# A change to a kernel

A Trainium2 kernel in Tile. Each change is traced through the code before it is run; then its result is given, and at the end why.

## The inputs

From the reference program:

~~~python
D_MODEL = 1024
BATCH = 1
SEQ = 256
DEPTH = 1
D_MIX = D_MODEL
D_CONV = D_MIX // 2
CONV_GROUPS = 8
D_GLA = D_MIX - D_CONV
GLA_HEADS = 4
HEAD_V = D_GLA // GLA_HEADS
HEAD_K = HEAD_V // 2
D_GLA_K = GLA_HEADS * HEAD_K
GATE_RANK = 16
GATE_NORMALIZER = 16.0
CHUNK = 64
D_FF = 2816
CONV_WIDTH = 3
EPS = 1e-6
SPLIT_SIZES = (D_CONV, D_CONV, D_CONV,
               D_GLA_K, D_GLA_K, D_GLA, D_GLA,
               GATE_RANK, GATE_RANK)
D_IN = sum(SPLIT_SIZES)
QBLK = 128
P_DIM = 256
MLA_HEADS = 8
Q_LORA = 256
KV_LORA = 128
NOPE_D = 64
ROPE_D = 32
V_D = 64
ROPE_THETA = 10000.0
ML_HEADS = 4
ML_HD = 128
ML_W = ML_HEADS * ML_HD
CONV_K = 4
MIX_W = MLA_HEADS * V_D + ML_W
IN_W = Q_LORA + KV_LORA + ROPE_D + ML_W + ML_W + ML_HEADS + ML_HEADS
N_GROUPS = 4
EXPERTS_PER_GROUP = 8
N_EXPERTS = N_GROUPS * EXPERTS_PER_GROUP
TOP_K = 2
D_EXPERT = 256
MOE_BLK = 128
_drawn_inputs = setup_inputs
def setup_inputs(seed=0):
    out = dict(first_inputs(seed))
    for name, value in second_inputs(seed + 1).items():
        if name != "x":
            out[name + "_2"] = value
    return out
def setup_inputs(seed=0):
    import zlib
    import numpy as np
    out = dict(_drawn_inputs(seed))
    spreads = {}
    factors = {'gate_bias_fwd': 2.871,
     'gate_bias_bwd': 2.804,
     'q_norm_g_2': 8.0,
     'kv_norm_g_2': 7.984,
     'conv_b_2': 3.882,
     'b_igate_2': 64.0,
     'mh_norm_g_2': 13.791,
     'ml_skip_2': 24.863,
     'b_router_group_2': 64.0,
     'b_router_expert_2': 42.057,
     'norm_ple_g_2': 64.0,
     'norm_ffn_g_2': 6.189}
    for name, (base, spread) in spreads.items():
        noise = np.random.default_rng([zlib.crc32(name.encode()), seed]).standard_normal(out[name].shape)
        drawn = base * np.exp(spread * noise) if base else spread * noise
        out[name] = jnp.asarray(drawn.astype(out[name].dtype))
    for name, factor in factors.items():
        out[name] = (out[name] * factor).astype(out[name].dtype)
    return out
~~~

## The kernel

This version passes the check below. Parts that the changes do not touch are left out, as marked.

~~~python
import math
from contextlib import ExitStack
import numpy as np
import concourse.bass as bass
import concourse.tile as tile
from concourse import mybir
FT = mybir.dt.float32
FR = mybir.dt.float32r
BF = mybir.dt.bfloat16
I32 = mybir.dt.int32
U32 = mybir.dt.uint32
AF = mybir.ActivationFunctionType
OP = mybir.AluOpType
AX = mybir.AxisListType
PSUM = bass.MemoryType.PSUM
T = 256
D = 1024
KT = 8
FF = 22
EPS = 1e-6
LAG = 2
COLS = {}
def _col_layout():
    at = 0
# ... lines 25 to 51 left out
    def activation(self, out, in_, func, **kw):
        name = self.SETS.get(func)
        if name:
            self.table(name)
        i = self.eng.activation(out, in_, func, **kw)
        if name:
            if self.load is not None:
                self.order(i.ins, self.load)
            self.users.append(i.ins)
        return i
class Kern:
    def __init__(self, ctx, tc, I, out, dump=None):
        self.ctx, self.tc, self.I, self.out, self.dump = ctx, tc, I, out, dump
        self.nc = tc.nc
        self.V, self.A, self.PE, self.SP, self.G = self.nc.vector, Act(tc), self.nc.tensor, self.nc.sync, self.nc.gpsimd
    def col(self, name, i=0, rows=slice(None)):
        at, n = COLS[name]
        return self.cols[rows, at + i:at + i + 1]
    def copy_r(self, out, in_, scale=1.0):
        self.A.activation(out, in_, AF.Copy, scale=scale)
    def split(self, hl, src, scale=None):
        if scale is None:
            self.A.activation(hl[:, 0], src, AF.Copy)
            self.V.tensor_tensor(hl[:, 1], src, hl[:, 0].bitcast(FT), op=OP.subtract)
        else:
            self.A.activation(hl[:, 0], src, AF.Copy, scale=scale)
            self.V.scalar_tensor_tensor(hl[:, 1], src, scale, hl[:, 0].bitcast(FT), op0=OP.mult, op1=OP.subtract)
    def mm3(self, ps, wH, wL, xH, xL, first, last):
        mm = self.PE.matmul
        mm(ps, wH, xH, start=first, stop=False, skip_group_check=True)
        mm(ps, wH, xL, start=False, stop=False, skip_group_check=True)
        mm(ps, wL, xH, start=False, stop=last, skip_group_check=True)
    def mm(self, ps, lhsT, rhs, first=True, last=True):
        self.PE.matmul(ps, lhsT, rhs, start=first, stop=last, skip_group_check=True)
    def rsqrt(self, out, src):
        self.A.activation(out, src, AF.Ln, bias=self.epsc[:, 0:1])
        self.A.activation(out, out, AF.Exp, scale=-0.5)
    def acc(self, name="acc"):
        return self.pp.tile([128, 512], FT, name=name, tag="acc", bufs=4)
    def bank(self, name="mm"):
        return self.pp.tile([128, 512], FT, name=name, tag="mm", bufs=4)
# ... lines 93 to 102 left out
    def _load(self):
        j = self.n_load
        if j < len(self.pages):
            src, n = self.pages[j]
# ... lines 107 to 110 left out
    def _prep(self):
        u = self.n_prep
        pg, i = self.where[u]
        while pg not in self.raw_t:
            self._load()
        hl = self.wring.tile([128, 2, 1024], FR, name="hl", tag="hl", bufs=self.hl_bufs)
# ... lines 117 to 132 left out
    def strips(self, extra=None, bank=None):
        bank = bank or self.bank
        ps = [bank(), bank()]
# ... lines 136 to 154 left out
    def run(self):
        tc, nc, ctx = self.tc, self.nc, self.ctx
        self.const = ctx.enter_context(tc.tile_pool(name="const", bufs=1))
# ... lines 158 to 164 left out
        self.lp = ctx.enter_context(tc.tile_pool(name="long", bufs=1, reuse_waits="tile"))
        with tc.tile_pool(name="b1", bufs=1) as self.b1:
# ... lines 167 to 171 left out
        if self.dump in ("x1", "x2"):
# ... lines 173 to 177 left out
    def consts(self):
        nc, V, A, G = self.nc, self.V, self.A, self.G
        c = self.const
        jp = self.bm.tile([128, 128], I32, name="jp")
        G.iota(jp, pattern=[[1, 128]], base=0, channel_multiplier=-1)
        self.ident = c.tile([128, 128], FT, name="ident")
        V.tensor_scalar(self.ident, jp, 0, None, op0=OP.is_equal)
        self.ident1 = self.bm.tile([128, 128], FT, name="ident1")
        V.tensor_scalar(self.ident1, self.ident, 1.0, None, op0=OP.add)
        self.upper = c.tile([128, 128], I32, name="upper")
        V.tensor_scalar(self.upper, jp, 0, None, op0=OP.is_gt)
        self.ones = c.tile([128, 128], FT, name="ones")
        G.memset(self.ones, 1.0)
        self.onesh = c.tile([128, 128], FT, name="onesh")
        G.memset(self.onesh, 1.0 / 128)
    def mixer(self, bm_cm):
        nc, V, A, G, PE, SP = self.nc, self.V, self.A, self.G, self.PE, self.SP
        I, b1, c, bm = self.I, self.b1, self.const, self.bm
        mm, mm3, col = self.mm, self.mm3, self.col
# ... lines 197 to 214 left out
        xHL = self.lp.tile([128, 2, KT, T], FR, name="xHL", tag="hlA")
# ... lines 216 to 218 left out
        for kt in range(KT):
# ... lines 220 to 226 left out
        for kt in range(0, KT, 2):
# ... lines 228 to 241 left out
        for kt in range(KT):
# ... lines 243 to 250 left out
        V.scalar_tensor_tensor(q, pq, 0.125, rb_b2, op0=OP.mult, op1=OP.mult)
        V.tensor_tensor(k, pk, rb_b2, op=OP.mult)
        V.tensor_tensor(rb2, rb, rb, op=OP.mult)
# ... lines 254 to 262 left out
        for s in range(4):
            src = ppre[s // 2][:, (s % 2) * T:(s % 2 + 1) * T]
            A.activation(e[:, s], src, AF.Abs, bias=col("gate_bias", s))
            V.tensor_scalar(mn[:, s], src, col("gate_bias", s), 0.0, op0=OP.add, op1=OP.min)
        A.activation(e, e, AF.Exp, scale=-1.0)
        A.activation(e, e, AF.Ln, bias=self.epsc[:, 1:2])
# ... lines 269 to 274 left out
        for d, m in ((0, 63), (1, 64)):
            sl = cum[:, 2 * d:2 * d + 2]
# ... lines 277 to 281 left out
        A.activation(en, cmf, AF.Exp, scale=-1.0 / 16)
        A.activation(ep, cmf, AF.Exp, scale=1.0 / 16)
        A.activation(fac, fac, AF.Exp, scale=1.0 / 16)
# ... lines 285 to 289 left out
        for u in range(4):
            hl = self.take().rearrange("p a (k m) -> p a k m", k=2)
# ... lines 292 to 305 left out
        ps = [[self.acc() for r in range(2)] for d in range(2)]
        at = bm.tile([128, 2, 2, 2, 128], FT, name="at")
# ... lines 308 to 328 left out
        for g, pg in enumerate(self.strips()):
# ... lines 330 to 358 left out
        pc, pv_ = self.strips()
        gcr, u0 = cvt("gcr"), cvt("u")
        V.tensor_tensor(gcr, pc, rb2_b2, op=OP.mult)
        V.tensor_tensor(u0, pv_, gcr, op=OP.mult)
        po = [self.acc(), self.acc()]
# ... lines 364 to 366 left out
        for g in range(2):
# ... lines 368 to 374 left out
            sl = slice(2 * g, 2 * g + 2)
# ... lines 376 to 383 left out
        pb, pc = self.strips()
        conv_out(0, u0, pb)
        gcr, u1 = cvt("gcr"), cvt("u")
        V.tensor_tensor(gcr, pc, rb2_b2, op=OP.mult)
        pv_, pb = self.strips()
        V.tensor_tensor(u1, pv_, gcr, op=OP.mult)
        conv_out(2, u1, pb)
        acc = [self.acc() for _ in range(4)]
        order = (0, 1, 4, 5, 6, 7, 2, 3)
        for n, kt in enumerate(order[:6]):
# ... lines 394 to 397 left out
        xHL = self.lp.tile([128, 2, KT, T], FR, name="xHL2", tag="hlA")
# ... lines 399 to 402 left out
    def boundary(self, acc, xT, g_post, g_next, xHL):
        V, A, b1, mm, col = self.V, self.A, self.b1, self.mm, self.col
        sq = b1.tile([128, KT, T], FT, name="sqy", tag="w8", bufs=3)
        y = b1.tile([128, KT, T], FT, name="yg", tag="w8", bufs=3)
        ps = self.bank()
# ... lines 408 to 418 left out
        for b in range(4):
            sl = slice(2 * b, 2 * b + 2)
# ... lines 421 to 427 left out
        ps = self.bank()
        for kt in range(KT):
            self.mm(ps[:, 0:T], self.onesD, self.sq[:, kt], kt == 0, kt == KT - 1)
        self.rsqrt(out, ps[:, 0:T])
    def feed_forward(self):
        V, A, b1, mm, col, tc = self.V, self.A, self.b1, self.mm, self.col, self.tc
        ff_cm = tc.tile_pool(name="ff", bufs=1, reuse_waits="tile")
        ff = ff_cm.__enter__()
        self.b2c_cm = tc.tile_pool(name="b2c", bufs=1, side="right", reuse_waits="tile")
        self.b2c = self.b2c_cm.__enter__()
        r2 = b1.tile([128, T], FT, name="rn", tag="rp", bufs=2)
        acc = [self.acc() for _ in range(4)]
        NG = FF // 2
        aHL = {}
        for n in range(NG + 1):
            if n < NG:
                pg = self.strips()
# ... lines 445 to 449 left out
                for h in range(2):
                    V.tensor_tensor(w[:, 2 * h:2 * h + 2], pg[h], rb, op=OP.mult)
                    for s in range(2):
                        j = 2 * h + s
                        i = h * FF + 2 * n + s
                        A.activation(u[:, j], w[:, j], AF.Copy, scale=col("conv_ffn", 44 + i))
                        V.scalar_tensor_tensor(u[:, j, 1:], w[:, j, :-1], col("conv_ffn", i), u[:, j, 1:], op0=OP.mult,
                                               op1=OP.add)
                        V.scalar_tensor_tensor(u[:, j, :-1], w[:, j, 1:], col("conv_ffn", 88 + i), u[:, j, :-1],
# ... lines 459 to 462 left out
                aHL[n] = ff.tile([128, 2, 2, T], FR, name="aHL", tag="aHL", bufs=3)
                self.split(aHL[n], u[:, 2:4])
            if n:
                a = aHL.pop(n - 1)
                if n == NG:
                    self.rows_product(acc, [self.take(), self.take()], [a[:, :, 0], a[:, :, 1]], False, True)
                    self.pump()
                else:
                    for j in range(2):
                        self.rows_product(acc, [self.take()], [a[:, :, j]], n == 1 and j == 0, False)
                        self.pump()
            if n == 2:
                self.consts2(ff)
            if n == 4:
# ... lines 477 to 483 stand in the diff
        ff_cm.__exit__(None, None, None)
        if self.dump == "x2":
            self.SP.dma_start(self.out, self.x2T)
    def bcast_rows(self, ap, n, rows=128):
        return bass.AP(tensor=ap.tensor, offset=ap.offset, ap=[[0, rows], [1, n]])
    def consts2(self, ff):
        V, A, G, SP, c, b2c, I, col = self.V, self.A, self.G, self.SP, self.const, self.b2c, self.I, self.col
        self.w_m = b2c.tile([128, 3, 4, 128], FT, name="w_m")
        SP.dma_start(self.w_m, I["w_m"])
        self.wr = c.tile([128, KT, 36], FT, name="wr")
# ... lines 494 to 501 stand in the diff
        pi_ = ff.tile([128, T], I32, name="pos_i", tag="cv", bufs=3)
        G.dma_start(pi_[r], self.bcast_rows(I["pos"], T, 64))
        cs = self.cs = b2c.tile([128, T], FT, name="cs")
        G.memset(cs[0:64], 1.0)
        ang = ff.tile([128, T], FT, name="ang", tag="cv", bufs=3)
        kk = ff.tile([128, T], FT, name="kk", tag="cv", bufs=3)
        V.tensor_copy(ang[r], pi_[r])
        V.tensor_scalar(ang[r], ang[r], col("rope", 0, r), None, op0=OP.mult)
        V.tensor_scalar(kk[r], ang[r], 1.0 / (2 * math.pi), col("rope", 1, r), op0=OP.mult, op1=OP.add)
        V.tensor_scalar(kk[r], kk[r], 12582912.0, None, op0=OP.add)
# ... lines 512 to 514 left out
        V.tensor_scalar(ang[r], ang[r], col("rope", 2, r), 3.1415925, op0=OP.add, op1=OP.min)
        V.tensor_scalar(ang[r], ang[r], -3.1415925, None, op0=OP.max)
        A.activation(cs[r], ang[r], AF.Sin)
        V.tensor_scalar(cs[r], cs[r], col("rope", 3, r), None, op0=OP.mult)
        tri = self.tri = b2c.tile([128, 384], FT, name="tri")
        G.memset(tri, 0.0)
        for a0 in (0, 256):
            G.affine_select(out=tri[:, a0:a0 + 128], in_=tri[:, a0:a0 + 128], pattern=[[1, 128]], base=0,
                            channel_multiplier=-1, compare_op=OP.is_ge, fill=1e30)
        sel = self.sel = b2c.tile([128, 4, 128], FT, name="sel")
        G.memset(sel, 1.0)
        G.affine_select(out=sel, in_=sel, pattern=[[-1, 4], [0, 128]], base=-32, channel_multiplier=1,
                        compare_op=OP.is_equal, fill=0.0)
        rep = self.rep = b2c.tile([128, 64], FT, name="rep")
        for i in range(2):
            for j in range(2):
                V.tensor_copy(rep[64 + 32 * i:96 + 32 * i, 32 * j:32 * j + 32], self.ident[0:32, 0:32])
        mrow = self.mrow = b2c.tile([128, 128], BF, name="mrow")
        mcol = self.mcol = b2c.tile([128, 2, 512], BF, name="mcol")
        G.memset(mrow, 0.0)
        G.memset(mrow[0:1, 0:64], 1.0)
        G.memset(mcol, 0.0)
        G.memset(mcol[0:1, 0].rearrange("p (a k) -> p a k", a=4)[:, :, 64:128], -1e30)
        G.memset(mcol[0:1, 1].rearrange("p (a k) -> p a k", a=2)[:, :, 192:256], -1e30)
        self.rows = b2c.tile([128, 3, T], FT, name="rows")
        G.memset(self.rows, 0.0)
    def block2(self):
        tc, nc, c = self.tc, self.nc, self.const
        V, A, G, PE, SP, I = self.V, self.A, self.G, self.PE, self.SP, self.I
        mm, mm3, col = self.mm, self.mm3, self.col
        lp = self.lp
        b2_cm = tc.tile_pool(name="b2", bufs=1, reuse_waits="tile")
        b2 = b2_cm.__enter__()
        x2T, r3, cs = self.x2T, self.r3, self.cs
# ... lines 549 to 567 left out
        V.tensor_tensor(fz[g], pmi[g, 0], r3[g], op=OP.mult)
# ... lines 569 to 571 left out
        A.activation(fe[g], fz[g], AF.Abs, bias=col("gate_if", 1, g))
        A.activation(fe[g], fe[g], AF.Exp, scale=-1.0)
        A.activation(fe[g], fe[g], AF.Ln, bias=self.epsc[g, 1:2])
# ... lines 575 to 580 left out
        A.activation(rr, rr, AF.Exp, scale=-0.5)
# ... lines 582 to 588 left out
        V.tensor_tensor_scan(out=bb[g], data0=fz[g], data1=fe[g], initial=0.0, op0=OP.add, op1=OP.subtract)
        V.scalar_tensor_tensor(rows[g, 0], iz[g], col("gate_if", 0, g), bb[g], op0=OP.add, op1=OP.subtract)
        V.tensor_tensor_scan(out=rows[g, 1], data0=rows[g, 0], data1=rows[g, 0], initial=0.0, op0=OP.max, op1=OP.max)
        V.tensor_tensor(iz[g], bb[g], rows[g, 1], op=OP.add)
        A.activation(rows[g, 2], iz[g], AF.Exp, scale=-1.0)
# ... lines 594 to 600 left out
        for b, ps in enumerate(self.strips(bank=self.acc)):
# ... lines 602 to 608 left out
        for b, ps in enumerate(self.strips(bank=self.acc)):
            V.tensor_tensor(sz[:, 2 * b:2 * b + 2], ps, r3b, op=OP.mult)
        A.activation(sz, sz, AF.Silu)
        hl = self.take()
# ... lines 613 to 625 left out
        for u in range(2):
            hl = self.take().rearrange("p a (h k m) -> p a h k m", h=4, k=2)
# ... lines 628 to 639 left out
        def soft(t, h0):
            n = 4 if t == 0 else 2
            ks = 128 * (t + 1)
# ... lines 643 to 657 left out
        def attend(hp, p0, p1):
            po = self.acc()
# ... lines 660 to 716 left out
        def ml_out(hp):
# ... lines 718 to 755 left out
            for i in range(2):
                h = 2 * hp + i
                V.scalar_tensor_tensor(o[:, i], ps[:, i * T:(i + 1) * T], col("mh_norm", h), xc[:, h], op0=OP.mult,
                                       op1=OP.add)
            V.tensor_tensor(o, o, sz[:, 2 * hp:2 * hp + 2], op=OP.mult)
            self.split(yHL[:, :, 4 + 2 * hp:6 + 2 * hp], o)
# ... lines 762 to 777 left out
        self.ring = self.ctx.enter_context(tc.tile_pool(name="ring", bufs=1, reuse_waits="tile"))
        self.load_pages(2 + self.NR)
        acc = [[self.acc() for n in range(2)] for t in range(2)]
        for t in range(2):
            for kt in range(KT):
                mm(acc[t][kt // 4][:, (kt % 4) * 128:(kt % 4 + 1) * 128], x2T[:, kt, t * 128:(t + 1) * 128], self.ident,
                   kt % 4 == 0, False)
        for kts in [(kt,) for kt in range(5)] + [(5, 6, 7)]:
            hls = [self.take() for _ in kts]
            for t in range(2):
                ts = slice(t * 128, (t + 1) * 128)
                for n in range(2):
                    ns = slice(n * 512, (n + 1) * 512)
                    for hl, kt in zip(hls, kts):
                        mm3(acc[t][n], yHL[:, 0, kt, ts], yHL[:, 1, kt, ts], hl[:, 0, ns], hl[:, 1, ns], False,
                            kt == KT - 1)
            self.pump()
        self.x3_ps = acc
        self.b2c_cm.__exit__(None, None, None)
        self.wring_cm.__exit__(None, None, None)
        if self.dump == "x3":
            x3 = c.tile([128, 2, D], FT, name="x3", tag="c8")
            for t in range(2):
                for n in range(2):
                    V.tensor_copy(x3[:, t, n * 512:(n + 1) * 512], acc[t][n])
# ... lines 803 to 815 stand in the diff
                self.page2 = self.lp.tile([128, 2, 2048], dt, name="pg2", tag="hlB")
            t = self.page2[:, j]
            if dt != self.page2.dtype:
# ... lines 819 to 826 stand in the diff
    def load_pages(self, n):
        while self.todo and self.n_page < n:
            e, j = self.todo.pop(0)
            self.epages[e, j] = self.page(self.I["we"][3 * e + j])
    def rsqrt_col(self, pool, out, x, n):
        V = self.V
        yi = pool.tile([128, n], I32, name="rs_i", tag="rs_i", bufs=2)
        t = pool.tile([128, n], FT, name="rs_t", tag="rs_t", bufs=2)
        V.tensor_scalar(yi, x.bitcast(I32), 1, None, op0=OP.logical_shift_right)
        V.tensor_scalar(yi, yi, -1, 0x5f3759df, op0=OP.mult, op1=OP.add)
        y = yi.bitcast(FT)
        for i in range(3):
            V.tensor_tensor(t, y, y, op=OP.mult)
            V.scalar_tensor_tensor(t, t, -0.5, x, op0=OP.mult, op1=OP.mult)
            V.scalar_tensor_tensor(out, t, 1.5, y, op0=OP.add, op1=OP.mult)
            y = out
    def moe(self):
        tc, nc, c, lp = self.tc, self.nc, self.const, self.lp
        V, A, G, PE, SP, I = self.V, self.A, self.G, self.PE, self.SP, self.I
        mm, mm3, col = self.mm, self.mm3, self.col
        ctx = self.ctx
# ... lines 848 to 854 stand in the diff
        G.iota(ie, pattern=[[256, 32]], base=0, channel_multiplier=0, allow_small_or_imprecise_dtypes=True)
        ig = mp.tile([128, 16], FT, name="ig")
        G.iota(ig, pattern=[[512, 16]], base=0, channel_multiplier=0, allow_small_or_imprecise_dtypes=True)
        rev = mp.tile([128, 8], FT, name="rev")
        G.iota(rev, pattern=[[-1, 8]], base=8, channel_multiplier=0, allow_small_or_imprecise_dtypes=True)
        upb = mp.tile([128, 128], BF, name="upb")
        V.tensor_copy(upb, self.upper)
        onb = mp.tile([128, 128], BF, name="onb")
        V.memset(onb, 1.0)
        x3 = c.tile([128, 2, D], FT, name="x3", tag="c8")
        hr = lp.tile([128, 2, 2, D], FR, name="hr", tag="hlA")
        ss = mp.tile([128, 4], FT, name="ss")
        xt = mp.tile([128, 2, KT, 128], FT, name="x3T", tag="xg", bufs=2)
        lg = mp.tile([128, 2, 36], FT, name="lg")
        r4 = mp.tile([128, 2], FT, name="r4")
        for t in range(2):
            for n in range(2):
                ps = self.x3_ps[t][n]
                ns = slice(n * 512, (n + 1) * 512)
                V.tensor_copy(x3[:, t, ns], ps)
                sqj = mp.tile([128, 512], FT, name="sqj", tag="gh", bufs=2)
                A.activation(sqj, ps, AF.Square, accum_out=ss[:, 2 * t + n:2 * t + n + 1])
            s1 = ss[:, 2 * t:2 * t + 1]
            V.tensor_tensor(s1, s1, ss[:, 2 * t + 1:2 * t + 2], op=OP.add)
            V.tensor_scalar(s1, s1, 1.0 / D, EPS, op0=OP.mult, op1=OP.add)
            for n in range(2):
                pt = self.bank()
                for k in range(4):
                    kt = 4 * n + k
                    PE.transpose(pt[:, k * 128:(k + 1) * 128], x3[:, t, kt * 128:(kt + 1) * 128], self.ident)
                A.activation(xt[:, t, 4 * n:4 * n + 4], pt.rearrange("p (k m) -> p k m", k=4), AF.Copy)
            A.activation(hr[:, 0, t], x3[:, t], AF.Copy)
            (V, G)[t].tensor_tensor(hr[:, 1, t], x3[:, t], hr[:, 0, t].bitcast(FT), op=OP.subtract)
            self.rsqrt_col(mp, r4[:, t:t + 1], s1, 1)
            pr = self.bank()
            for kt in range(KT):
                mm(pr[:, 0:36], xt[:, t, kt], self.wr[:, kt], kt == 0, kt == KT - 1)
            V.scalar_tensor_tensor(lg[:, t], pr[:, 0:36], r4[:, t:t + 1], self.br, op0=OP.mult, op1=OP.add)
        def first_max(src, n, name):
            m = mp.tile([128, 2], FT, name=name + "m")
            V.tensor_reduce(m, src, axis=AX.X, op=OP.max)
            eq = mp.tile([128, 2, n], FT, name=name + "e")
            V.tensor_tensor(eq, src, m[:, :, None].to_broadcast([128, 2, n]), op=OP.is_equal)
            V.tensor_tensor(eq, eq, rev[:, None, 0:n].to_broadcast([128, 2, n]), op=OP.mult)
            k = mp.tile([128, 2], FT, name=name + "k")
# ... lines 900 to 905 stand in the diff
        V.tensor_tensor(gd, gl, gm[:, :, None].to_broadcast([128, 2, 4]), op=OP.subtract)
        A.activation(gd, gd, AF.Exp)
        es = mp.tile([128, 2, 4, 8], FT, name="es")
        V.tensor_tensor(es, lg[:, :, 0:32].rearrange("p t (g e) -> p t g e", g=4),
                        go[:, :, :, None].to_broadcast([128, 2, 4, 8]), op=OP.mult)
# ... lines 911 to 917 left out
        for n, o in enumerate((o1, o2)):
# ... lines 919 to 921 left out
            oh.append(t_.rearrange("p t g e -> p t (g e)"))
        V.tensor_tensor(pk, oh[0], oh[1], op=OP.add)
        prk = self.bank()
# ... lines 925 to 931 left out
        mxi = mp.tile([128, 1], I32, name="mxi")
        V.tensor_copy(mxi, mxc)
        cw = mp.tile([128, 5, 2], FT, name="cw")
        p2 = mp.tile([128, 2], FT, name="p2")
        gs = mp.tile([128, 2], FT, name="gs")
        V.tensor_tensor(p2, m2, m1, op=OP.subtract)
        A.activation(p2, p2, AF.Exp)
        V.tensor_reduce(gs, gd, axis=AX.X, op=OP.add)
        V.scalar_tensor_tensor(gs, p2, 1.0, gs, op0=OP.add, op1=OP.mult)
        V.reciprocal(cw[:, 2], gs)
        V.tensor_tensor(cw[:, 3], cw[:, 2], p2, op=OP.mult)
        rk = mp.tile([128, 2, 32], FT, name="rk")
        V.tensor_tensor(rk, prk[:, 0:64].rearrange("p (t e) -> p t e", t=2), ie[:, None].to_broadcast([128, 2, 32]),
                        op=OP.add)
        for n in range(2):
            V.tensor_tensor(oh[n], oh[n], rk, op=OP.mult)
            V.tensor_reduce(cw[:, n], oh[n], axis=AX.X, op=OP.add)
# ... lines 949 to 954 stand in the diff
        def gather_prep(b):
            gh = mp.tile([128, 2, T], FR, name="gh", tag="gh", bufs=2)
            for t in range(2):
                for j in range(2):
                    g = 2 * b + j
                    o = gh[:, t, j * 128:(j + 1) * 128]
                    V.tensor_scalar(o, ic, cg[:, 0, t, g:g + 1], None, op0=OP.is_equal)
                    V.scalar_tensor_tensor(o, ic, cg[:, 1, t, g:g + 1], o.bitcast(FT), op0=OP.is_equal, op1=OP.add)
            xgs[b] = (gh, mp.tile([128, KT, T], FT, name="xg", tag="xg", bufs=2))
        def gather(b, k2):
            gh, xg = xgs[b]
            ps = self.bank()
            for k in range(2):
                kt = 2 * k2 + k
                ks = slice(kt * 128, (kt + 1) * 128)
                for t in range(2):
                    for s in range(2):
                        mm(ps[:, k * T:(k + 1) * T], hr[:, s, t, ks], gh[:, t], t + s == 0, t + s == 2)
                if k:
                    A.activation(xg[:, kt], ps[:, k * T:(k + 1) * T], AF.Copy, scale=col("g_moe", kt))
                else:
                    V.tensor_scalar(xg[:, kt], ps[:, k * T:(k + 1) * T], col("g_moe", kt), None, op0=OP.mult)
        def scatter_prep(g):
            gt = mp.tile([128, T], FR, name="gt", tag="gt", bufs=2)
            ws = mp.tile([128, 4], FT, name="wsl", tag="wsl", bufs=3)
# ... lines 980 to 986 stand in the diff
            V.tensor_tensor(ws[:, 2:3], ws[:, 0:1], ws[:, 1:2], op=OP.add)
            V.scalar_tensor_tensor(jk, gt.bitcast(FT), 1.0, rowb[:, 4], op0=OP.mult, op1=OP.mult, accum_out=ws[:, 3:4])
            gts[g] = (gt, ws[:, 2:3], ws[:, 3:4])
        ys = {}
        def up(g):
            xg = xgs[g // 2][1]
            ps = self.bank()
            for kt in range(KT):
                for e in range(2):
# ... lines 996 to 1002 stand in the diff
        def act_t(a):
# ... lines 1004 to 1010 stand in the diff
            gt, ws = gts[g][:2]
            yh = mp.tile([128, 2, D], FR, name="yh", tag="yh", bufs=1)
            for n in range(2):
                ps = self.bank()
                ns = slice(n * 512, (n + 1) * 512)
                for f in range(2):
                    for e in range(2):
                        w = pages[2 * g + e, 2].rearrange("p (f n) -> p f n", f=2)
                        mm(ps[64 * e:64 * e + 64], at[:, f, 64 * e:64 * e + 64], w[:, f, ns], f == 0, f == 1)
                A.activation(yh[:, 0, ns], ps, AF.Copy, scale=ws)
                V.scalar_tensor_tensor(yh[:, 1, ns], ps, ws, yh[:, 0, ns].bitcast(FT), op0=OP.mult, op1=OP.subtract)
            ys[g] = yh
        def scatter(g):
            gt, yh = gts.pop(g)[0], ys.pop(g)
# ... lines 1025 to 1036 stand in the diff
            ps = self.bank()
# ... lines 1038 to 1044 stand in the diff
        scatter_prep(0)
        for g in range(16):
            b = g // 2 + 1
            if g % 2 == 0 and b < 8:
                gather_prep(b)
            a = up(g)
            if g:
                scatter(g - 1)
            if b < 8:
                gather(b, 2 * (g % 2))
            at = act_t(a)
            if b < 8:
                gather(b, 2 * (g % 2) + 1)
# ... lines 1058 to 1081 stand in the diff
            t = slice(h * 128, (h + 1) * 128)
            for n in range(2):
                ns = slice(n * 512, (n + 1) * 512)
                ps = self.bank()
# ... lines 1086 to 1108 stand in the diff
                    V.scalar_tensor_tensor(gh[:, t], ids[:, 0:2 * NS], cw[:, 1, t:t + 1], gh[:, t].bitcast(FT),
                                           op0=OP.is_equal, op1=OP.add)
                xg = mp.tile([128, KT, 2 * NS], FT, name="xgo", tag="xg", bufs=2)
                for kt in range(KT):
                    ps = self.bank()
                    ks = slice(kt * 128, (kt + 1) * 128)
                    for t in range(2):
# ... lines 1116 to 1129 stand in the diff
                    V.scalar_tensor_tensor(gt[0:NS], rowb[0:NS, 1], pid, gt[0:NS].bitcast(FT), op0=OP.is_equal, op1=OP.add)
                    for n in range(2):
                        V.scalar_tensor_tensor(jk[0:NS], rowb[0:NS, n], pid, rowb[0:NS, 2 + n], op0=OP.is_equal,
                                               op1=OP.mult, accum_out=ws[0:NS, n:n + 1])
# ... lines 1134 to 1146 stand in the diff
                        ns = slice(n * 512, (n + 1) * 512)
                        ps = self.bank()
                        for f in range(2):
                            w = pg[2].rearrange("p (f n) -> p f n", f=2)
                            mm(ps[0:NS], at[:, f], w[:, f, ns], f == 0, f == 1)
                        A.activation(yh[0:NS, 0, ns], ps[0:NS], AF.Copy, scale=ws[0:NS, 2:3])
                        V.scalar_tensor_tensor(yh[0:NS, 1, ns], ps[0:NS], ws[0:NS, 2:3], yh[0:NS, 0, ns].bitcast(FT),
                                               op0=OP.mult, op1=OP.subtract)
                    for t in range(2):
# ... lines 1156 to 1218 stand in the diff
def _unit(a):
    return np.ascontiguousarray(a).reshape(128, 1024)
def _pages(units):
    assert len(units) % 2 == 0
    u = np.stack(units).reshape(len(units) // 2, 2, 128, 1024).transpose(0, 2, 1, 3)
    return np.ascontiguousarray(u).reshape(len(units) // 2, 128, 2048)
def layout(x):
    f = np.float32
    g = {k: np.asarray(v) for k, v in x.items()}
    A = {}
    A["xT"] = np.ascontiguousarray(g["x"][0].T.reshape(8, 128, T).transpose(1, 0, 2))
    cols = np.zeros((128, NCOL), f)
    def put(name, a):
        at, n = COLS[name]
        a = np.asarray(a, f)
        cols[:a.shape[1], at:at + n] = a.reshape(n, -1).T
# ... lines 1235 to 1250 left out
    put("g_ple", g["norm_ple_g_2"].reshape(8, 128))
    at = COLS["gate_if"][0]
    cols[32:36, at] = g["b_igate_2"][0]
    cols[32:36, at + 1] = g["b_fgate_2"][0]
    at = COLS["rope"][0]
    inv = (f(1) / np.power(f(10000.0), np.arange(0, 32, 2, dtype=f) / f(32))).astype(f)
    cols[64:128, at] = np.tile(inv, 4)
    cols[64:96, at + 1] = 0.25
    cols[64:96, at + 2] = math.pi / 2
    cols[64:96, at + 3] = 1.0
    cols[96:112, at + 3] = -1.0
    cols[112:128, at + 3] = 1.0
    at = COLS["slot"][0]
# ... lines 1264 to 1285 left out
    for kt in (0, 1, 4, 5, 6, 7, 2, 3):
# ... lines 1287 to 1321 left out
    wr = np.concatenate([g["w_router_expert_2"][0], g["w_router_group_2"][0]], 1)
# ... lines 1323 to 1346 left out
~~~

## The check

Each version is built for the chip and then run in the instruction-level simulator with its race detector on. The run must end, and the outputs must be finite and agree with the reference within bounds. A version can fail by a data race, a semaphore race, a deadlock, NaN or inf, wrong values, a read of memory that it has not written, or a refusal by the build. The simulator fills memory that was never written with NaN and refuses most reads of bytes that still belong to an earlier tile. Tile gives a tile its slot at its first write; tiles of one tag take their slots in the order in which the code first writes them, while other ready work may be reordered; a deadlock over slots is found when the kernel is built.

## Change 1, to the kernel above

~~~diff
--- before.py
+++ after.py
@@ -477,7 +477,7 @@
                 self.page_init()
                 self.wple = self.page(self.I["w_ple"][0])
                 self.load_pages(2)
-        self.r3 = self.const.tile([128, T], FT, name="r3")
+        self.r3 = self.b2c.tile([128, T], FT, name="r3")
         self.x2T = self.xT
         xHL = self.lp.tile([128, 2, KT, T], FR, name="x2HL", tag="hlA")
         self.boundary(acc, self.xT, "g_ffn_post", "g_mix2", xHL)
@@ -494,8 +494,6 @@
         SP.dma_start(self.wr, I["w_r"])
         self.br = c.tile([128, 36], FT, name="br")
         SP.dma_start(self.br, self.bcast_rows(I["b_r"], 36))
-        self.pT = c.tile([128, 2, T], FT, name="pT")
-        SP.dma_start(self.pT, I["pT"])
         at = COLS["g_moe"][0]
         V.tensor_tensor(self.wr, self.wr, self.cols[:, at:at + KT, None].to_broadcast([128, KT, 36]), op=OP.mult)
         r = slice(64, 128)
@@ -803,13 +801,13 @@
             SP.dma_start(self.out, x3)
             return
         self.moe()
-    NR, NX = 11, 2
+    NR, NX = 11, 3
     def page_init(self):
         self.n_page = 0
         self.todo = [(2 * g + e, j) for g in range(16) for j in range(3) for e in range(2)]
         self.epages = {}
     def page(self, src, dt=FT):
-        j = self.n_page % (2 + self.NR + self.NX)
+        j = self.n_page % (3 + self.NR + self.NX)
         self.n_page += 1
         if j < 2:
             if j == 0:
@@ -819,8 +817,10 @@
                 t = t.bitcast(dt)
         elif j < 2 + self.NR:
             t = self.ring.tile([128, 2048], dt, name="pg", tag=f"pg{j}")
+        elif j < 2 + self.NR + self.NX:
+            t = self.mp.tile([128, 2048], dt, name="px", tag=f"px{j}")
         else:
-            t = self.mp.tile([128, 2048], dt, name="px", tag="px", bufs=self.NX)
+            t = self.const.tile([128, 2048], dt, name="pc", tag="c8")
         if src is not None:
             self.SP.dma_start(t, src)
         return t
@@ -848,7 +848,7 @@
         mp = self.mp = ctx.enter_context(tc.tile_pool(name="moe", bufs=1, side="right", reuse_waits="tile"))
         pages, load_pages = self.epages, self.load_pages
         load_pages(2 + self.NR + self.NX)
-        ic = mp.tile([128, 128], FT, name="ic")
+        ic = c.tile([128, 128], FT, name="ic", tag="onesh")
         G.iota(ic.rearrange("p (e r) -> p e r", e=2), pattern=[[256, 2], [1, 64]], base=0, channel_multiplier=0,
                allow_small_or_imprecise_dtypes=True)
         ie = mp.tile([128, 32], FT, name="ie")
@@ -900,6 +900,9 @@
             V.tensor_reduce(k, eq, axis=AX.X, op=OP.max)
             V.tensor_tensor(eq, eq, k[:, :, None].to_broadcast([128, 2, n]), op=OP.is_equal)
             return m, eq
+        pT = mp.tile([128, 2, T], FT, name="pT", tag="gh", bufs=2)
+        A.dma_start(pT, I["pT"])
+        load_pages(3 + self.NR + self.NX)
         gl = lg[:, :, 32:36]
         gm, go = first_max(gl, 4, "g")
         gd = mp.tile([128, 2, 4], FT, name="gd")
@@ -949,6 +952,8 @@
         cg = mp.tile([128, 2, 2, 16], FT, name="cg")
         V.tensor_tensor(cg, cw[:, 0:2, :, None].to_broadcast([128, 2, 2, 16]),
                         ig[:, None, None].to_broadcast([128, 2, 2, 16]), op=OP.subtract)
+        identR = c.tile([128, 128], FR, name="identR", tag="upper")
+        V.tensor_copy(identR, self.ident)
         acc = [[self.acc() for n in range(2)] for t in range(2)]
         xgs = {}
         gts = {}
@@ -980,7 +985,7 @@
             pid = col("slot", g)
             V.tensor_scalar(gt, rowb[:, 0], pid, None, op0=OP.is_equal)
             V.scalar_tensor_tensor(gt, rowb[:, 1], pid, gt.bitcast(FT), op0=OP.is_equal, op1=OP.add)
-            jk = mp.tile([128, T], FT, name="jk", tag="jk", bufs=2)
+            jk = mp.tile([128, T], FT, name="jk", tag="jkk")
             for n in range(2):
                 V.scalar_tensor_tensor(jk, rowb[:, n], pid, rowb[:, 2 + n], op0=OP.is_equal, op1=OP.mult,
                                        accum_out=ws[:, n:n + 1])
@@ -996,7 +1001,7 @@
                     w = pages[2 * g + e, kt // 4].rearrange("p (k n) -> p k n", k=4)
                     s0 = (g % 2) * 128 + 64 * e
                     mm(ps[64 * e:64 * e + 64], xg[:, kt, s0:s0 + 64], w[:, kt % 4], kt == 0, kt == KT - 1)
-            a = mp.tile([128, T], FT, name="ea", tag="ea", bufs=2)
+            a = mp.tile([128, T], FT, name="ea", tag="ea")
             A.activation(a, ps[:, 0:T], AF.Silu, scale=gts[g][2])
             V.scalar_tensor_tensor(a, ps[:, T:2 * T], gts[g][2], a, op0=OP.mult, op1=OP.mult)
             return a
@@ -1004,7 +1009,7 @@
             ps = self.bank()
             for f in range(2):
                 PE.transpose(ps[:, f * 128:(f + 1) * 128], a[:, f * 128:(f + 1) * 128], self.ident)
-            at = mp.tile([128, 2, 128], FT, name="eat", tag="eat", bufs=2)
+            at = mp.tile([128, 2, 128], FT, name="eat", tag="eat")
             V.tensor_copy(at, ps[:, 0:T].rearrange("p (f s) -> p f s", f=2))
             return at
         def down(g, at):
@@ -1025,12 +1030,16 @@
             for t in range(2):
                 for n in range(2):
                     for s in range(2):
-                        mm(acc[t][n], gt[:, t * 128:(t + 1) * 128], yh[:, s, n * 512:(n + 1) * 512],
-                           g == 0 and s == 0, g == 15 and s == 1)
+                        mm(acc[t][n], gt[:, t * 128:(t + 1) * 128], yh[:, s, n * 512:(n + 1) * 512], False,
+                           g == 15 and s == 1)
         gather_prep(0)
         for k2 in range(4):
             gather(0, k2)
-        self.ple()
+        for t in range(2):
+            for n in range(2):
+                for s in range(2):
+                    mm(acc[t][n], identR, hr[:, s, t, n * 512:(n + 1) * 512], s == 0, False)
+        self.ple(pT)
         rowb = mp.tile([128, 5, T], FT, name="rowb", tag="rowb")
         V.tensor_copy(cw[:, 4], r4)
         for n2 in range(3):
@@ -1038,7 +1047,7 @@
             nn = 2 if n2 < 2 else 1
             for n in range(nn):
                 for t in range(2):
-                    dg = mp.tile([128, 128], FT, name="dg", tag="dg", bufs=3)
+                    dg = mp.tile([128, 128], FT, name="dg", tag="dg", bufs=2)
                     V.tensor_scalar(dg, self.ident, cw[:, 2 * n2 + n, t:t + 1], None, op0=OP.mult)
                     mm(ps[:, n * T + t * 128:n * T + (t + 1) * 128], self.ones, dg)
             A.activation(rowb[:, 2 * n2:2 * n2 + nn], ps[:, 0:nn * T].rearrange("p (a t) -> p a t", a=nn), AF.Copy)
@@ -1058,24 +1067,18 @@
             down(g, at)
             if g < 15:
                 scatter_prep(g + 1)
-            load_pages(1 + 6 * g + 6 + 2 + self.NR + self.NX)
+            if g == 11:
+                self.overflow(acc, hr, cw, rowb, mxi)
+            load_pages(1 + 6 * g + 6 + 3 + self.NR + self.NX + (3 if g >= 11 else 0))
+        wpg = [self.page(I["wpg"][j]) for j in range(4)]
         scatter(15)
-        wpg = [self.page(I["wpg"][j]) for j in range(4)]
-        for t in range(2):
-            for n in range(2):
-                sl = x3[:, t, n * 512:(n + 1) * 512]
-                V.tensor_tensor(sl, acc[t][n], sl, op=OP.add)
-        self.overflow(x3, hr, cw, rowb, mxi)
-        if self.dump == "x4":
-            SP.dma_start(self.out, x3)
-            return
-        self.tail(x3, wpg)
-    def ple(self):
+        self.tail(acc, wpg)
+    def ple(self, pT):
         mp = self.mp
         w = [mp.tile([128, 2, 1024], FR, name="wpl", tag="xg", bufs=2), mp.tile([128, 2, 1024], FR, name="wpl", tag="yh")]
         pHL = mp.tile([128, 2, 2, T], FR, name="pHL", tag="rowb")
         self.pl = mp.tile([128, 2, D], FT, name="pl")
-        for hl, src in ((pHL, self.pT), (w[0], self.wple[:, 0:1024]), (w[1], self.wple[:, 1024:2048])):
+        for hl, src in ((pHL, pT), (w[0], self.wple[:, 0:1024]), (w[1], self.wple[:, 1024:2048])):
             self.A.activation(hl[:, 0], src, AF.Copy)
             self.G.tensor_tensor(hl[:, 1], src, hl[:, 0].bitcast(FT), op=OP.subtract)
         for h in range(2):
@@ -1086,23 +1089,21 @@
                 for kt in range(2):
                     self.mm3(ps, pHL[:, 0, kt, t], pHL[:, 1, kt, t], w[kt][:, 0, ns], w[kt][:, 1, ns], kt == 0, kt == 1)
                 self.A.activation(self.pl[:, h, ns], ps, AF.Copy, scale=0.5)
-    def overflow(self, x4, hr, cw, rowb, mxi):
+    def overflow(self, acc, hr, cw, rowb, mxi):
         tc, nc, mp = self.tc, self.nc, self.mp
         V, A, G, PE, SP, I = self.V, self.A, self.G, self.PE, self.SP, self.I
         mm, col = self.mm, self.col
         NS = 96
         most = nc.values_load(mxi[0:1, 0:1], min_val=0, max_val=T)
+        pg = [self.page(None) for _ in range(3)]
         with tc.If(most > 64):
-            ids = mp.tile([128, 2 * NS + 2], FT, name="ids")
+            ids = self.const.tile([128, 2 * NS + 2], FT, name="ids", tag="wr")
             G.iota(ids[:, 0:2 * NS], pattern=[[1, 2 * NS]], base=64, channel_multiplier=0,
                    allow_small_or_imprecise_dtypes=True)
             G.iota(ids[:, 2 * NS:], pattern=[[NS, 2]], base=64, channel_multiplier=1, allow_small_or_imprecise_dtypes=True)
             with tc.For_i(0, 32, 1) as e:
-                pg = []
                 for j in range(3):
-                    t = self.ring.tile([128, 2048], FT, name="po", tag=f"pg{2 + j}")
-                    SP.dma_start(t, I["we"][bass.ds(e * 3 + j, 1)].rearrange("o p n -> p (o n)"))
-                    pg.append(t)
+                    SP.dma_start(pg[j], I["we"][bass.ds(e * 3 + j, 1)].rearrange("o p n -> p (o n)"))
                 gh = mp.tile([128, 2, 2 * NS], FR, name="gho", tag="gh", bufs=2)
                 for t in range(2):
                     V.tensor_scalar(gh[:, t], ids[:, 0:2 * NS], cw[:, 0, t:t + 1], None, op0=OP.is_equal)
@@ -1116,14 +1117,13 @@
                         for s in range(2):
                             mm(ps[:, 0:2 * NS], hr[:, s, t, ks], gh[:, t], t + s == 0, t + s == 2)
                     V.tensor_scalar(xg[:, kt], ps[:, 0:2 * NS], col("g_moe", kt), None, op0=OP.mult)
-                acc = [[self.acc() for n in range(2)] for t in range(2)]
                 for q in range(2):
                     ps = self.bank()
                     for kt in range(KT):
                         w = pg[kt // 4].rearrange("p (k n) -> p k n", k=4)
                         mm(ps[0:NS], xg[:, kt, q * NS:(q + 1) * NS], w[:, kt % 4], kt == 0, kt == KT - 1)
                     gt = mp.tile([128, T], FR, name="gto", tag="gt", bufs=2)
-                    jk = mp.tile([128, T], FT, name="jko", tag="jk", bufs=2)
+                    jk = mp.tile([128, T], FT, name="jko", tag="jkk")
                     ws = mp.tile([128, 4], FT, name="wso", tag="wsl", bufs=3)
                     pid = ids[0:NS, 2 * NS + q:2 * NS + q + 1]
                     V.tensor_scalar(gt[0:NS], rowb[0:NS, 0], pid, None, op0=OP.is_equal)
@@ -1134,13 +1134,13 @@
                     V.tensor_tensor(ws[0:NS, 2:3], ws[0:NS, 0:1], ws[0:NS, 1:2], op=OP.add)
                     V.scalar_tensor_tensor(jk[0:NS], gt[0:NS].bitcast(FT), 1.0, rowb[0:NS, 4], op0=OP.mult, op1=OP.mult,
                                            accum_out=ws[0:NS, 3:4])
-                    a = mp.tile([128, T], FT, name="eao", tag="ea", bufs=2)
+                    a = mp.tile([128, T], FT, name="eao", tag="ea")
                     A.activation(a[0:NS], ps[0:NS, 0:T], AF.Silu, scale=ws[0:NS, 3:4])
                     V.scalar_tensor_tensor(a[0:NS], ps[0:NS, T:2 * T], ws[0:NS, 3:4], a[0:NS], op0=OP.mult, op1=OP.mult)
                     pt = self.bank()
                     for f in range(2):
                         PE.transpose(pt[:, f * NS:(f + 1) * NS], a[0:NS, f * 128:(f + 1) * 128], self.ident[0:NS, 0:NS])
-                    at = mp.tile([128, 2, NS], FT, name="eato", tag="eat", bufs=2)
+                    at = mp.tile([128, 2, NS], FT, name="eato", tag="eat")
                     V.tensor_copy(at, pt[:, 0:2 * NS].rearrange("p (f s) -> p f s", f=2))
                     yh = mp.tile([128, 2, D], FR, name="yho", tag="yh", bufs=1)
                     for n in range(2):
@@ -1156,63 +1156,67 @@
                         for n in range(2):
                             for s in range(2):
                                 mm(acc[t][n], gt[0:NS, t * 128:(t + 1) * 128], yh[0:NS, s, n * 512:(n + 1) * 512],
-                                   q == 0 and s == 0, q == 1 and s == 1)
-                for t in range(2):
-                    for n in range(2):
-                        sl = x4[:, t, n * 512:(n + 1) * 512]
-                        V.tensor_tensor(sl, acc[t][n], sl, op=OP.add)
+                                   False, False)
                 V.tensor_scalar(ids, ids, 256.0, None, op0=OP.add)
-    def tail(self, x4, wpg):
-        tc, nc, c, lp, mp = self.tc, self.nc, self.const, self.lp, self.mp
-        V, A, G, PE, SP, I = self.V, self.A, self.G, self.PE, self.SP, self.I
-        mm, mm3, col = self.mm, self.mm3, self.col
+    def tail(self, acc, wpg):
+        lp, mp = self.lp, self.mp
+        V, A, PE, SP, I = self.V, self.A, self.PE, self.SP, self.I
         gf = mp.tile([128, D], FT, name="gf", tag="xg", bufs=2)
         SP.dma_start(gf, self.bcast_rows(I["g_final"], D))
         hls = []
         for kt in range(KT):
             hl = self.page(None, FR).rearrange("p (a n) -> p a n", a=2)
-            self.split(hl, wpg[kt // 2][:, (kt % 2) * 1024:(kt % 2 + 1) * 1024])
+            self.split(hl, wpg[kt // 2][:, (kt % 2) * 1024:(kt % 2 + 1) * 1024], self.col("g_ple", kt))
             hls.append(hl)
-        sqj = mp.tile([128, D], FT, name="sqk", tag="xg", bufs=2)
-        ss = mp.tile([128, 2], FT, name="ss5")
+        x4 = self.page(None).rearrange("p (t n) -> p t n", t=2)
+        if self.dump == "x4":
+            for t in range(2):
+                for n in range(2):
+                    V.tensor_copy(x4[:, t, n * 512:(n + 1) * 512], acc[t][n])
+            SP.dma_start(self.out, x4)
+            return
+        xHL = lp.tile([128, 2, 2, KT * 128], FR, name="x4HL", tag="hlA")
+        sqj = mp.tile([128, 512], FT, name="sqk", tag="gh", bufs=2)
+        ss = mp.tile([128, 4], FT, name="ss5")
         r5 = mp.tile([128, 2], FT, name="r5")
         for t in range(2):
-            A.activation(sqj, x4[:, t], AF.Square, accum_out=ss[:, t:t + 1])
-        V.tensor_scalar(ss, ss, 1.0 / D, EPS, op0=OP.mult, op1=OP.add)
-        self.rsqrt_col(mp, r5, ss, 2)
-        V.tensor_scalar(r5, r5, 0.5, None, op0=OP.mult)
-        xHL = lp.tile([128, 2, KT, T], FR, name="x4HL", tag="hlA")
-        for k2 in range(4):
-            ps = self.bank()
-            for k in range(2):
-                kt = 2 * k2 + k
-                for t in range(2):
-                    PE.transpose(ps[:, k * T + t * 128:k * T + (t + 1) * 128], x4[:, t, kt * 128:(kt + 1) * 128],
-                                 self.ident)
-                self.split(xHL[:, :, kt], ps[:, k * T:(k + 1) * T], col("g_ple", kt))
+            for n in range(2):
+                ns = slice(n * 512, (n + 1) * 512)
+                V.tensor_copy(x4[:, t, ns], acc[t][n])
+                A.activation(sqj, acc[t][n], AF.Square, accum_out=ss[:, 2 * t + n:2 * t + n + 1])
+                ps = self.bank()
+                for k in range(4):
+                    kt = 4 * n + k
+                    PE.transpose(ps[:, k * 128:(k + 1) * 128], x4[:, t, kt * 128:(kt + 1) * 128], self.ident)
+                self.split(xHL[:, :, t, ns], ps)
+            s1 = ss[:, 2 * t:2 * t + 1]
+            V.tensor_tensor(s1, s1, ss[:, 2 * t + 1:2 * t + 2], op=OP.add)
+            V.tensor_scalar(s1, s1, 4.0 / D, 4 * EPS, op0=OP.mult, op1=OP.add)
+            self.rsqrt_col(mp, r5[:, t:t + 1], s1, 1)
         out = mp.tile([128, 2, D], FT, name="fo", tag="yh")
-        th = mp.tile([128, 2, 512], FT, name="th", tag="rowb")
         s6 = mp.tile([128, 4], FT, name="s6")
         r6 = mp.tile([128, 2], FT, name="r6")
         for t in range(2):
-            ts = slice(t * 128, (t + 1) * 128)
-            acc = [self.acc(), self.acc()]
-            for kt in range(KT):
-                for n in range(2):
-                    ns = slice(n * 512, (n + 1) * 512)
-                    mm3(acc[n], xHL[:, 0, kt, ts], xHL[:, 1, kt, ts], hls[kt][:, 0, ns], hls[kt][:, 1, ns], kt == 0,
-                        kt == KT - 1)
             for n in range(2):
                 ns = slice(n * 512, (n + 1) * 512)
-                A.activation(th[:, n], acc[n], AF.Tanh, scale=r5[:, t:t + 1])
-                V.scalar_tensor_tensor(th[:, n], th[:, n], 1.0, self.pl[:, t, ns], op0=OP.add, op1=OP.mult)
-                V.tensor_tensor(x4[:, t, ns], x4[:, t, ns], th[:, n], op=OP.add)
-                A.activation(sqj[:, ns], x4[:, t, ns], AF.Square, accum_out=s6[:, 2 * t + n:2 * t + n + 1])
-            V.tensor_tensor(ss[:, t:t + 1], s6[:, 2 * t:2 * t + 1], s6[:, 2 * t + 1:2 * t + 2], op=OP.add)
-            V.tensor_scalar(ss[:, t:t + 1], ss[:, t:t + 1], 1.0 / D, EPS, op0=OP.mult, op1=OP.add)
-            self.rsqrt_col(mp, r6[:, t:t + 1], ss[:, t:t + 1], 1)
-            V.scalar_tensor_tensor(out[:, t], x4[:, t], r6[:, t:t + 1], gf, op0=OP.mult, op1=OP.mult)
-            SP.dma_start(self.out[:, t], out[:, t])
+                ps = self.bank()
+                for kt in range(KT):
+                    ks = slice(kt * 128, (kt + 1) * 128)
+                    self.mm3(ps, xHL[:, 0, t, ks], xHL[:, 1, t, ks], hls[kt][:, 0, ns], hls[kt][:, 1, ns], kt == 0,
+                             kt == KT - 1)
+                th = mp.tile([128, 512], FT, name="th", tag="gh", bufs=2)
+                A.activation(th, ps, AF.Tanh, scale=r5[:, t:t + 1])
+                V.scalar_tensor_tensor(th, th, 1.0, self.pl[:, t, ns], op0=OP.add, op1=OP.mult)
+                V.tensor_tensor(x4[:, t, ns], x4[:, t, ns], th, op=OP.add)
+                A.activation(th, x4[:, t, ns], AF.Square, accum_out=s6[:, 2 * t + n:2 * t + n + 1])
+            s1 = s6[:, 2 * t:2 * t + 1]
+            V.tensor_tensor(s1, s1, s6[:, 2 * t + 1:2 * t + 2], op=OP.add)
+            V.tensor_scalar(s1, s1, 1.0 / D, EPS, op0=OP.mult, op1=OP.add)
+            self.rsqrt_col(mp, r6[:, t:t + 1], s1, 1)
+            for n in range(2):
+                ns = slice(n * 512, (n + 1) * 512)
+                V.scalar_tensor_tensor(out[:, t, ns], x4[:, t, ns], r6[:, t:t + 1], gf[:, ns], op0=OP.mult, op1=OP.mult)
+                SP.dma_start(self.out[:, t, ns], out[:, t, ns])
 def _strip(w, cols):
     k = w.shape[0] // 128
     return w[:, cols].reshape(k, 128, -1).transpose(1, 0, 2)
~~~

### Trace

1. The diff, hunk by hunk.
   - `r3` moves from the `const` pool to `b2c`.
   - `pT` leaves `consts2`. It becomes an `mp` tile of tag `gh`, loaded by `A.dma_start`.
   - The page ring grows to 17 slots: 0–1 in `page2`, 2–12 in `ring`, 13–15 `px13..15`, 16 in const tag `c8`.
   - `ic` takes const tag `onesh`, `identR` takes `upper`, `ids` takes `wr`.
   - `jk`, `ea` and `eat` drop to one buffer, `dg` to two.
   - The four `acc` banks are opened by `identR` times `hr`; scatter never starts them.
   - `overflow` moves to `g == 11` inside the group loop, takes three ring pages, and adds into `acc`.
   - `tail` reads `acc`, keeps `x4` in a page, and folds `g_ple` into the weights.

2. `r3`. The pool `b2c` is entered in `feed_forward` before the new tile, and is closed after `self.x3_ps = acc`. The printed reads, such as `V.tensor_tensor(fz[g], pmi[g, 0], r3[g], op=OP.mult)`, lie in `block2` before that exit. This closes.

3. Is the `c8` page written over a live `x3`? `load_pages(3 + self.NR + self.NX)` loads page 16 after the loop that transposes `x3` and builds `hr`. The late `V.tensor_tensor(sl, acc[t][n], sl, op=OP.add)` is removed, so no printed read of `x3` follows. The page's first write waits for the tile's accessors. Its size also agrees: 2048 fp32 in both.

4. The borrowed const tags.
   - `upper` is read by `V.tensor_copy(upb, self.upper)`, which stands before `identR`.
   - `wr` is last read by the router matmul, long before `ids`: 194 fp32 against 288.
   - `onesh` and `ic` are both 512 bytes per partition. The readers of `onesh` are in omitted lines, so nothing is claimed of them.

5. PSUM accumulation. The first matmul per bank is `mm(acc[t][n], identR, hr[:, s, t, ...], s == 0, False)`. Each covers all 512 columns and 128 partitions, so the bits are cleared and then set over the bank. Scatter and overflow then add with `first` false. The two parts of `hr` sum to `x3`, so `acc` holds the residual as the removed addition did. Both operands are float32r. The arithmetic closes.

6. Page counts. Page 0 is `wple`; until `overflow` takes its pages, expert page k is page k+1.
   - After `g = 0` the limit is 1+0+6+17 = 24. Page 23 reuses the slot of page 6, the last page of group 0.
   - After `g = 10` the limit is 84.
   - At `g = 11`, `overflow` takes pages 84, 85, 86, that is slots 16, 0, 1. Their former pages 67, 68, 69 hold experts 66–68 of group 11, all consumed by `down(11, at)`.

7. The limit then becomes 1+66+6+17+3 = 93, so pages 87–92 are loaded. Pages 90–92 reuse the slots of pages 73–75, which group 12 has yet to read. Does that block? Those DMAs wait for `up(12)`, whose own pages are already loaded, and nothing in `up(12)` needs pages 90–92. This is a late load, not a cycle. Page 99 is the last expert page; `wpg` takes 100–103, `hls` 104–111, `x4` 112. All their earlier holders are read by then.

8. What is live when `overflow` is entered at `g = 11`? The order in that trip is `up(11)`, `scatter(10)`, `act_t`, `down(11, at)`, `scatter_prep(12)`, then `self.overflow(acc, hr, cw, rowb, mxi)`. `scatter(11)` is written in the next trip, under `if g: scatter(g - 1)` with `g = 12`.
   - `ys[11]` is `yh`, `tag="yh", bufs=1`, written by `down(11)` and not yet read.
   - `gts` holds `gt(11)` and `gt(12)`, `tag="gt", bufs=2`, both unread by their scatter.

9. Inside `tc.If(most > 64)` and `For_i`, the body allocates `yh = mp.tile([128, 2, D], FR, name="yho", tag="yh", bufs=1)`. Its first write is `A.activation(yh[0:NS, 0, ns], ...)`, and it needs the only `yh` slot. That slot belongs to `yh(11)` until its last accessors finish. These are `mm(acc[t][n], gt[...], yh[:, s, ...], False, ...)` of `scatter(11)`.

10. Can `scatter(11)` be scheduled ahead of the block to free it? An `If` is scheduled as a discrete unit, with no outside instruction interleaved. `scatter(11)` also writes the same `acc` banks as the overflow matmuls that precede it in the code. Its writes are therefore ordered after theirs. The overflow matmuls read `yho`, which needs `yh(11)` released, which needs `scatter(11)`, which follows the overflow matmuls. The ring is closed.

11. The same holds for `gto`, `tag="gt", bufs=2`. Both slots hold `gt(11)` and `gt(12)`, whose readers `scatter(11)` and `scatter(12)` come after the block. The first `V.tensor_scalar(gt[0:NS], ...)` inside the loop has no slot. Before the change `overflow` ran after `scatter(15)`, when both tags were free; the move removed that.

12. Does the run-time condition rescue it? The slot demand arises when the block is built, whether or not `most` exceeds 64. The cycle does not depend on the data.

13. The other tags in the block.
    - `gh`: the last gather, b = 6, ended in this trip, so both slots come free.
    - `xg`: `xgs[6]` stays live and `xgs[5]` was read by `up(11)`, so one slot is free for `xgo`.
    - `ea`, `eat` and `jkk` have no outstanding readers beyond code already written.
    - `wsl` has three slots, and `ws(11)` is finished after `down(11)`.

    Only `yh` and `gt` are blocked.

14. `tail`. With weights scaled by `g_ple` and `ss` scaled by `4.0 / D` with `4 * EPS`, the reciprocal root gives 0.5 of the former value. This equals the dropped `V.tensor_scalar(r5, r5, 0.5, ...)`. The `xHL` blocks hold `x4` transposed per `kt`, matching `ks`. No fault appears here.

15. Weighing. The slot cycle over `yh` and `gt` is certain on every schedule and is met when the kernel is built, before any value exists. A total of space cannot be formed from the printed lines. The forecast is a deadlock over slots, caused by entering `overflow` between `down(11)` and `scatter(11)`.

Verdict before the run: it deadlocks (chance of passing: 5 in 100).

### Result

The version deadlocked.

~~~text
DeadlockException: Deadlock detected!
Tile gto_6137 (needed by I-6055, BassTileConditionalBlock from kernel.py::1099) is waiting for a slot of tag 'gt' of pool 'moe' (bufs=2); all of that tag's slots are held by gt_5939, gt_6030.
Tile pg_6225 (needed by I-6226, InstDMACopy from kernel.py::825) is waiting for a slot of tag 'pg5' of pool 'ring' (bufs=1); all of that tag's slots are held by pg_5849.
Tile pg_6227 (needed by I-6228, InstDMACopy from kernel.py::825) is waiting for a slot of tag 'pg6' of pool 'ring' (bufs=1); all of that tag's slots are held by pg_5851.
Tile pg_6229 (needed by I-6230, InstDMACopy from kernel.py::825) is waiting for a slot of tag 'pg7' of pool 'ring' (bufs=1); all of that tag's slots are held by pg_5853.
Tile pg_6320 (needed by I-6321, InstDMACopy from kernel.py::825) is waiting for a slot of tag 'pg8' of pool 'ring' (bufs=1); all of that tag's slots are held by pg_5855.
Tile pg_6322 (needed by I-6323, InstDMACopy from kernel.py::825) is waiting for a slot of tag 'pg9' of pool 'ring' (bufs=1); all of that tag's slots are held by pg_5857.
Tile pg_6324 (needed by I-6325, InstDMACopy from kernel.py::825) is waiting for a slot of tag 'pg10' of pool 'ring' (bufs=1); all of that tag's slots are held by pg_5948.
Tile pg_6326 (needed by I-6327, InstDMACopy from kernel.py::825) is waiting for a slot of tag 'pg11' of pool 'ring' (bufs=1); all of that tag's slots are held by pg_5950.
Tile pg_6328 (needed by I-6329, InstDMACopy from kernel.py::825) is waiting for a slot of tag 'pg12' of pool 'ring' (bufs=1); all of that tag's slots are held by pg_5952.
Tile px_6330 (needed by I-6331, InstDMACopy from kernel.py::825) is waiting for a slot of tag 'px13' of pool 'moe' (bufs=1); all of that tag's slots are held by px_5954.
Tile px_6411 (needed by I-6412, InstDMACopy from kernel.py::825) is waiting for a slot of tag 'px14' of pool 'moe' (bufs=1); all of that tag's slots are held by px_5956.
[cut]
~~~

## Trying a fix

Steps 8 to 11 found this: the message's gto_6137 is the block's `gto`, and holders gt_5939 and gt_6030 are the tiles of groups 11 and 12. The listed page waits follow; the list is cut. `scatter(11)` must precede `overflow`, freeing both tags with the move kept.

~~~diff
--- before.py
+++ after.py
@@ -1058,5 +1058,5 @@
                 gather_prep(b)
             a = up(g)
-            if g:
+            if g and g != 12:
                 scatter(g - 1)
             if b < 8:
@@ -1069,4 +1069,5 @@
                 scatter_prep(g + 1)
             if g == 11:
+                scatter(g)
                 self.overflow(acc, hr, cw, rowb, mxi)
             load_pages(1 + 6 * g + 6 + 3 + self.NR + self.NX + (3 if g >= 11 else 0))
~~~

With `scatter(11)` ahead of the block, `yh` is free and only group 12 holds a `gt` slot. One slot serves both `gto` tiles, as the single `yh` slot already served two `yho` tiles in the passing version. Each group is still scattered once, and page 90 waits only for `up(12)`. The remaining risk is a later fault that the deadlock hid: first writes of ring pages inside the loop, or values. Chance of passing: 66 in 100.

The patched version deadlocked.

~~~text
DeadlockException: Deadlock detected!
Tile gto_6145 (needed by I-6063, BassTileConditionalBlock from kernel.py::1100) is waiting for a slot of tag 'gt' of pool 'moe' (bufs=2); only 1 of that tag's slots is held (by gt_6030), but this control-flow block can't start until as many are free as its body uses.
Tile pg_6233 (needed by I-6234, InstDMACopy from kernel.py::825) is waiting for a slot of tag 'pg5' of pool 'ring' (bufs=1); all of that tag's slots are held by pg_5849.
Tile pg_6235 (needed by I-6236, InstDMACopy from kernel.py::825) is waiting for a slot of tag 'pg6' of pool 'ring' (bufs=1); all of that tag's slots are held by pg_5851.
Tile pg_6237 (needed by I-6238, InstDMACopy from kernel.py::825) is waiting for a slot of tag 'pg7' of pool 'ring' (bufs=1); all of that tag's slots are held by pg_5853.
[cut]
~~~

### A second try, on top of the first

The first patch fell short: gt_5939, group 11's tile, no longer holds a slot, but gt_6030, from `scatter_prep(12)`, does. The body writes `gto` for `q` 0 and 1, two tiles, and `bufs=2` leaves one beside gt_6030, whose reader `scatter(12)` follows the block. So reuse of one slot inside the body does not suffice, contrary to the forecast. The waits from pg_6233 on are page loads behind the block; the list is cut. Group 12's tile must be written after the block. Calling `scatter_prep(g + 1)` after `overflow` supplies that without more space; `wsl` is then also free for both `wso` tiles.

~~~diff
--- before.py
+++ after.py
@@ -1066,9 +1066,9 @@
                 gather(b, 2 * (g % 2) + 1)
             down(g, at)
-            if g < 15:
-                scatter_prep(g + 1)
             if g == 11:
                 scatter(g)
                 self.overflow(acc, hr, cw, rowb, mxi)
+            if g < 15:
+                scatter_prep(g + 1)
             load_pages(1 + 6 * g + 6 + 3 + self.NR + self.NX + (3 if g >= 11 else 0))
         wpg = [self.page(I["wpg"][j]) for j in range(4)]
~~~

At the block both `gt` slots, all three `wsl` slots and the `yh` slot are now free. `gho` and `xgo` need one slot each: group block 6's gathers have ended, and only `xgs[6]` holds an `xg` slot. `scatter_prep(12)` still precedes `up(12)`, which reads its scale. Pages 84 to 86 replace consumed ones. A hidden fault in the ring pages first written inside the loop, or in values, remains possible. Chance of passing: 74 in 100.

The patched version passed the check.

The run confirms that the build finds slots and the outputs agree, though the patched version was not run on a chip. The two patches together cure the fault and keep the move. Try 1's "freeing both tags" is false: one `gt` slot stayed held. Try 2's "must be written after the block" is too strong: a third `gt` buffer, space permitting, could also supply the slot. Try 1's "must precede" is too strong in the same way: more `yh` and `gt` buffers could supply those slots.

## Why change 1 failed

`scatter(11)` and `scatter(12)` could not free theirs first, because they add into the same `acc` banks as the block and are written after it. Before the change `overflow` ran after `scatter(15)`, when no such reader was left.

On a chip. The build stops while the instructions are being ordered, so no program exists and nothing reaches a chip.

The trace in hindsight. The forecast was right. Steps 8 to 11 decided it, and step 11 names the `gt` wait. Step 6 is false in two phrases. "hold experts 66–68" should read entries 66 to 68 of the page list, which are experts 22, 23 and 22. "all consumed by `down(11, at)`" is wrong too: the second index of their entries, `j`, is 0, 0 and 1, so `up(11)` reads them; `down` reads index 2. The slot numbers 16, 0, 1 stand. The result bears out step 7's count: the printed page waits begin at page 90. The `yh` cycle of step 9 is in neither printed message; `scatter(11)` before the block removes it in the patched version. Step 4 left the readers of `onesh` open.

To carry over. When a control-flow block is moved, list for each tag that its body uses the tiles whose last readers are written after the block. If those of them that are first written before the block and that the body does not itself use leave fewer slots than the block's body uses (at most `bufs`), and those readers must follow the block, the build deadlocks whatever the run-time condition.
